# Two-layer transformer forward pass with recurrent mixer, attention and top-2 expert routing

A Trainium2 kernel in Tile, and a series of changes to it. Each change is traced through the code, then its result is given.

The kernel keeps the residual `h` in SBUF and runs a recurrent mixer beside latent attention, a feed-forward block, a second attention layer and a mixture of eight experts. Most weights arrive by DMA and are used in pieces of at most 1024 columns; ScalarE and VectorE, in `First` with a helper engine, split each into a high and a low F32R part in the three-slot tags `whi` and `wlo`, and TensorE accumulates the products of the parts in PSUM. Routing takes the top two experts per token on VectorE, breaking ties by expert number. The tokens of each expert are gathered through 0/1 selection matrices, and the work of small experts after a `gate_up` is deferred through `after` and `tick`. Tile orders the work by data dependencies and by slots, `in_order` adds manual edges, and a `tc.If(rv > 0)` block reruns the experts with large capacity.

## The inputs

The reference program's inputs, by name, type and shape:

~~~text
x: float32 [1, 256, 1024]
norm_mix_0: float32 [1024]
w_in_0: float32 [1024, 2208]
shift_mu_0: float32 [1792]
rw_w0_0: float32 [512]
rw_w2_0: float32 [64, 512]
rw_a0_0: float32 [512]
rw_a2_0: float32 [64, 512]
rw_g2_0: float32 [128, 512]
rw_kk_0: float32 [512]
rw_ka_0: float32 [512]
rw_rk_0: float32 [8, 64]
rw_lnx_g_0: float32 [512]
rw_lnx_b_0: float32 [512]
mla_qnorm_0: float32 [256]
mla_wuq_0: float32 [256, 768]
mla_kvnorm_0: float32 [128]
mla_wukv_0: float32 [128, 1024]
w_out_0: float32 [1024, 1024]
norm_ffn_0: float32 [1024]
ffn_wg_0: float32 [1024, 2816]
ffn_wu_0: float32 [1024, 2816]
ffn_wd_0: float32 [2816, 1024]
norm_mix_1: float32 [1024]
w_in_1: float32 [1024, 3080]
fox_bf_1: float32 [8]
w_out_1: float32 [1024, 1024]
norm_ffn_1: float32 [1024]
router_1: float32 [1024, 8]
moe_wg_1: float32 [8, 1024, 3584]
moe_wu_1: float32 [8, 1024, 3584]
moe_wd_1: float32 [8, 3584, 1024]
final_norm: float32 [1024]
~~~

## The kernel

This version passes the check below. Parts that the changes do not touch are left out, as marked.

~~~python
import math
from contextlib import ExitStack, contextmanager
import numpy as np
import concourse.bass as bass
import concourse.tile as tile
from concourse import mybir
from concourse.bass import ds
F32 = mybir.dt.float32
F32R = mybir.dt.float32r
BF = mybir.dt.bfloat16
I32 = mybir.dt.int32
I16 = mybir.dt.int16
U8 = mybir.dt.uint8
AF = mybir.ActivationFunctionType
OP = mybir.AluOpType
AX = mybir.AxisListType
PSUM = bass.MemoryType.PSUM
S = 256
D = 1024
NH = 8
DFF = 2816
NFB = DFF // 128
NE = 8
DE = 3584
NFC = DE // 512
CDEC = -math.exp(-0.5)
NEG = -1.0e30
NWRAW = 6
# ... lines 29 to 31 left out
AHEAD = 2
PRE = 2
PLACE = (0, 4, 1, 5, 2, 6, 3, 7)
KIND = "LSLSLSLS"
NLARGE = 4
# ... lines 37 to 48 left out
    def rope(dim):
        inv = (f(10000.0) ** (-np.arange(0, dim, 2, dtype=f) / f(dim))).astype(f)
        ang = np.arange(S, dtype=f)[:, None] * inv[None, :]
        co, si = np.cos(ang), np.sin(ang)
        r = np.concatenate([co, co, -si, si], 1).reshape(2, 128, 2 * dim)
        return np.ascontiguousarray(r.transpose(1, 0, 2).reshape(128, 4 * dim)).astype(f)
# ... lines 55 to 68 left out
_CST, _CSL, _CSK, _MSK = _consts()
def _offsets(c):
    r, o = {}, 0
    for k, v in c.items():
        r[k] = (o, v.shape[1])
        o += v.shape[1]
    return r, o
_COFF, NCST = _offsets(_CST)
_LOFF, NCSL = _offsets(_CSL)
_KOFF, NCSK = _offsets(_CSK)
_VOFF = {}
# ... lines 80 to 83 left out
NVEC = _o
def build(tc, I, out, dbg=None, upto=99):
    with ExitStack() as es:
        _build(tc, tc.nc, es, I, out, dbg or {}, upto)
def _build(tc, nc, es, I, out, dbg, upto):
    const = es.enter_context(tc.tile_pool(name="const", bufs=1))
    wraw = es.enter_context(tc.tile_pool(name="wraw", bufs=NWRAW))
    whl = es.enter_context(tc.tile_pool(name="whl", bufs=3))
    small = es.enter_context(tc.tile_pool(name="small", bufs=2))
    def left(stack, name, bufs):
        return stack.enter_context(tc.tile_pool(name=name, bufs=bufs, reuse_waits="tile"))
    def right(stack, name, bufs):
        return stack.enter_context(tc.tile_pool(name=name, bufs=bufs, side="right", reuse_waits="tile"))
    big = {}
    def set_big(stack, bufs):
        big[0] = left(stack, "big", bufs)
    def b4(shape, name, dt=F32):
        return big[0].tile(shape, dt, name=name, tag="b4")
    banks = {}
    def set_banks(stack, **counts):
        banks.clear()
        for t, n in counts.items():
            banks[t] = stack.enter_context(tc.tile_pool(name="ps_" + t, bufs=n, space=PSUM, reuse_waits="tile"))
    def ps(shape, name, tag="ps"):
        return banks[tag].tile(shape, F32, name=name, tag=tag)
    @contextmanager
    def in_order(start=None):
# ... lines 111 to 114 left out
        for i in traced[start:]:
            if i.engine in (mybir.EngineType.PE, mybir.EngineType.Activation, mybir.EngineType.DVE):
                if i.engine in prev:
                    tc.add_manual_dep(i, prev[i.engine], mybir.DependencyInfo(
                        mybir.DependencyClass.NoSync, mybir.DependencyReason.DATA), reason="in order")
                prev[i.engine] = i.name
    def dump(name, ap):
        if name in dbg:
            nc.sync.dma_start(dbg[name], ap)
    def load_pieces(src, n, piece, mid=None):
        raws = []
        for j in range(0, n, piece):
            raw = wraw.tile([128, 1024], F32, name="raw", tag="raw")
# ... lines 128 to 133 left out
    def stream(src, n, piece=1024):
        raws = load_pieces(src, n, piece)
        def split(i):
            return split_raw(raws[i])
        return split
    def split_raw(raw):
        w = raw.shape[-1]
        hi = whl.tile([128, 1024], F32R, name="whi", tag="whi")
        lo = whl.tile([128, 1024], F32R, name="wlo", tag="wlo")
        split_to(hi[:, :w], lo[:, :w], raw)
        return hi[:, :w], lo[:, :w]
    def split_to(hi, lo, src):
        nc.scalar.copy(out=hi, in_=src)
        nc.vector.tensor_tensor(out=lo, in0=src, in1=hi.bitcast(F32), op=OP.subtract)
    def mm3(o, a, b, start, stop):
        nc.tensor.matmul(o, lhsT=a[0], rhs=b[0], start=start, stop=False)
        nc.tensor.matmul(o, lhsT=a[1], rhs=b[0], start=False, stop=False)
        nc.tensor.matmul(o, lhsT=a[0], rhs=b[1], start=False, stop=stop)
    h = const.tile([128, 2, D], F32, name="h")
    xv = I["x"].rearrange("(t p) d -> p t d", p=128)
    nc.sync.dma_start(h[:, 0], xv[:, 0])
    ident = const.tile([128, 128], F32, name="ident")
    csk = const.tile([128, NCSK], F32, name="csk")
    before = ExitStack()
    es.enter_context(before)
    bconst = before.enter_context(tc.tile_pool(name="bconst", bufs=1))
    vec = bconst.tile([128, NVEC], F32, name="vec")
    csl = bconst.tile([128, NCSL], F32, name="csl")
    def gain(k, n=D, t=None, o=0, eng=None):
        g = t if t is not None else b4([128, D], "gain")
        src = I[k]
        (eng or nc.gpsimd).dma_start(g[:, o:o + n],
                                     bass.AP(tensor=src.tensor, offset=src.offset, ap=[[0, 128], [1, n]]))
        return g
    def C(k):
        for offs, t in ((_COFF, cst), (_LOFF, csl), (_KOFF, csk)):
            if k in offs:
                o, n = offs[k]
                return t[:, o:o + n]
    def V(k, j):
        o, n = _VOFF[k]
        return vec[:, o + j:o + j + 1]
    pair_ = const.tile([128, 2], F32, name="eps")
    eps, dummy = pair_[:, 0:1], pair_[:, 1:2]
    nc.vector.memset(eps, 1e-6)
    def preload(func, after=None):
        after = eps if after is None else after.bitcast(F32)
        nc.scalar.activation(dummy, after, func, bias=eps, scale=0.0)
    preload(AF.Sqrt)
    rw = const.tile([128, 8, NE], F32, name="router")
    nc.gpsimd.dma_start(rw, I["router"].rearrange("(k p) e -> p k e", p=128))
    trib, onesb = (const.tile([128, 128], BF, name=n) for n in ("trib", "onesb"))
    iota = const.tile([128, 128], I16, name="iota")
    identb, causb = (bconst.tile([128, 128], BF, name=n) for n in ("identb", "causb"))
    def late_consts(pool):
        nc.sync.dma_start(csl, I["csl"])
        nc.sync.dma_start(csk, I["csk"])
        t = pool.tile([128, 6, 64], F32, name="T")
# ... lines 192 to 199 left out
        def __init__(self, n, name, alloc):
            self.t = [(alloc([128, 4, S], name + "h", F32R), alloc([128, 4, S], name + "l", F32R))
                      for _ in range(-(-n // 4))]
        def __call__(self, k, s=slice(None)):
            hi, lo = self.t[k // 4]
            return hi[:, k % 4, s], lo[:, k % 4, s]
        def four(self, q, s=slice(None)):
            hi, lo = self.t[q]
            return hi[:, :, s], lo[:, :, s]
    def tok(tb):
        return slice(tb * 128, (tb + 1) * 128)
    half = (slice(0, 512), slice(512, 1024))
    def rsqrt(y, x, t):
        nc.vector.tensor_scalar(t.bitcast(I32), x.bitcast(I32), 1, None, op0=OP.logical_shift_right)
        nc.vector.tensor_scalar(y.bitcast(I32), t.bitcast(I32), -1.0, float(0x5F3759DF), op0=OP.mult, op1=OP.add)
        for _ in range(3):
            nc.vector.scalar_tensor_tensor(t, y, -0.5, y, op0=OP.mult, op1=OP.mult)
            nc.vector.tensor_tensor(out=t, in0=t, in1=x, op=OP.mult)
            nc.vector.scalar_tensor_tensor(y, t, 1.5, y, op0=OP.add, op1=OP.mult)
    def rstd(tb, junk, mid=None):
        ss = small.tile([128, 2], F32, name="ss", bufs=4)
# ... lines 221 to 226 left out
        rs = small.tile([128, 1], F32, name="rs", bufs=4)
# ... lines 228 to 232 left out
        def __init__(self, g, t, alloc=None):
            self.g, self.t = g, t
            self.u = alloc and Blocks(8, "u", alloc)
        def rstd(self, tb):
            self.rs = rstd(tb, self.t[tb])
        def scale(self, tb, q):
            c = half[q]
            nc.vector.scalar_tensor_tensor(self.t[tb][:, c], h[:, tb, c], self.rs, self.g[:, c],
                                           op0=OP.mult, op1=OP.mult)
        def transpose(self, tb, q, tag="ps"):
            pt = ps([128, 4, 128], "pt", tag)
            for k in range(4):
                kb = 4 * q + k
                nc.tensor.transpose(pt[:, k, :], self.t[tb][:, kb * 128:(kb + 1) * 128], ident)
            return pt
        def block(self, tb, q, tag="ps"):
            hi, lo = self.u.four(q, tok(tb))
            split_to(hi, lo, self.transpose(tb, q, tag))
    class First:
        def __init__(self, src, n, help_, mid=None):
            self.n, self.w, self.help = n, {}, help_
            self.raws = load_pieces(src, 8 * n, 2 * n, mid)
        def split(self, i):
            raw, n = self.raws[i], self.n
            hi = whl.tile([128, 1024], F32R, name="whi", tag="whi")[:, :2 * n]
            lo = whl.tile([128, 1024], F32R, name="wlo", tag="wlo")[:, :2 * n]
            nc.scalar.copy(out=hi, in_=raw)
            for eng, c in ((nc.vector, slice(0, n)), (self.help, slice(n, 2 * n))):
                eng.tensor_tensor(out=lo[:, c], in0=raw[:, c], in1=hi[:, c].bitcast(F32), op=OP.subtract)
            self.w[i] = hi, lo
# ... lines 263 to 273 left out
    def ring_gain(k):
        return gain(k, t=wraw.tile([128, D], F32, name="raw", tag="raw"))
    def norm_tiles(stack, t=None):
        up = right(stack, "u", 4)
        if t is None:
            tp = right(stack, "un", 2)
            t = [tp.tile([128, D], F32, name="un") for _ in range(2)]
        return t, lambda s, n, d: up.tile(s, d, name="u", tag="u")
# ... lines 282 to 317 left out
    def attention(att, qT, kT, vtok, scale, res, tags):
        tS, tP, tO = tags
        sums = att.tile([128, 2, NH], F32, name="sums")
        ri = att.tile([128, 2, NH], F32, name="ri")
        y = [b4([128, NH, 64], "yt") for _ in range(2)]
        for hh in range(NH):
            j = hh % 4
            if j == 0:
                O = ps([128, 2, 4, 64], "O", tO)
# ... lines 327 to 333 left out
            mx = att.tile([128, 2], F32, name="mx")
            nc.vector.tensor_reduce(mx[:, 0:1], sc[:, 0:128], axis=AX.X, op=OP.max)
            nc.vector.tensor_reduce(mx[:, 1:2], sc[:, 128:384], axis=AX.X, op=OP.max)
            nm = att.tile([128, 2], F32, name="nm")
            nc.vector.tensor_scalar(nm, mx, -scale, None, op0=OP.mult)
            P = att.tile([128, 384], F32, name="P")
# ... lines 340 to 347 left out
            PT = att.tile([128, 384], F32, name="PTs")
# ... lines 349 to 400 left out
    def tok_step(acc, u, w, n, i, tb):
        for k in range(2):
            kb = 2 * i + k
            c = slice(k * n, (k + 1) * n)
            mm3(acc[tb], u(kb, tok(tb)), (w[0][:, c], w[1][:, c]), kb == 0, kb == 7)
# ... lines 406 to 430 left out
    def run(*gens):
        gens = list(gens)
        while gens:
            for g in list(gens):
                if next(g, "end") == "end":
                    gens.remove(g)
    def first_steps(gen, n):
        for _ in range(n):
            next(gen)
            yield
    def spread(gen, every, fill):
        for n, _ in enumerate(gen):
            if n % every == every - 1:
                next(fill, None)
        run(fill)
    def chain(*gens):
        for g in gens:
            yield from g
# ... lines 449 to 458 left out
    with ExitStack() as l0:
        set_banks(l0, ps=4, pp0=2, pp1=2)
        lc = left(l0, "l0const", 1)
        cst = lc.tile([128, NCST], F32, name="cst")
        cmask = lc.tile([128, 6, 64], U8, name="cmask")
# ... lines 464 to 470 left out
        def b1(name, w=S):
            return ch.tile([128, w], F32, name=name, tag="b1")
# ... lines 473 to 477 left out
        N = Norm(g0, [b4([128, D], "un") for _ in range(2)], b4)
# ... lines 479 to 489 left out
        omu = rp.tile([128, 14], F32, name="omu")
        mo = _VOFF["mu"][0]
        nc.vector.tensor_scalar(omu, vec[:, mo:mo + 14], -1.0, 1.0, op0=OP.mult, op1=OP.add)
        oka = rp.tile([128, 4], F32, name="oka")
        ko = _VOFF["ka"][0]
        nc.vector.tensor_scalar(oka, vec[:, ko:ko + 4], -1.0, 1.0, op0=OP.mult, op1=OP.add)
        rmask = rp.tile([128, S], F32, name="rmask")
        nc.gpsimd.memset(rmask, 1.0)
        nc.gpsimd.memset(rmask.rearrange("p (c t) -> p c t", t=64)[:, :, 0:1], 0.0)
        def c4(ap):
            return ap.rearrange("p (c t) -> p c t", t=64)
        def shift(b, acc, dst):
            t = b1("sh")
            nc.gpsimd.memset(t[:, 0:1], 0.0)
            nc.scalar.activation(t[:, 1:S], acc[:, 0:S - 1], AF.Copy, scale=V("mu", b))
            nc.vector.scalar_tensor_tensor(dst, acc, omu[:, b:b + 1], t, op0=OP.mult, op1=OP.add)
# ... lines 506 to 510 left out
        def lora(w, x):
            a = ps([128, S], "lo")
            nc.tensor.matmul(a, lhsT=w, rhs=x, start=True, stop=True)
            return a
# ... lines 515 to 525 left out
        def gates():
            for b in range(4):
                sg[b], aa[b] = b1("sg"), b1("aa")
                for w, dst, v in ((0, sg[b], "w0"), (1, aa[b], "a0")):
                    a = lora(wl2[:, w, b * 128:(b + 1) * 128], z["wa", 0])
                    nc.scalar.activation(dst, a, AF.Sigmoid, bias=V(v, b))
        def out_gates():
            for b in range(4):
                gg[b] = b1("gg")
                nc.vector.tensor_copy(gg[b], lora(wg2[:, b * 128:(b + 1) * 128], z["g", 0]))
        def decay(b):
            L = b1("L")
            nc.vector.tensor_tensor_scan(L, rmask, sg[b], 0.0, op0=OP.mult, op1=OP.add)
            Pt[b] = rp.tile([128, 260], F32, name=f"Pt{b}")
# ... lines 540 to 544 left out
        def keys(bs):
# ... lines 546 to 550 left out
            n2 = rt.tile([128, 3, 2, 2, 2], F32, name="rn")
# ... lines 552 to 574 left out
        def blockdiag(name, n=1, bufs=2):
            t = rt.tile([128, n, 4, 128], F32, name=name, bufs=bufs)
            nc.gpsimd.memset(t[0:64, :, :, 64:128], 0.0)
            nc.gpsimd.memset(t[64:128, :, :, 0:64], 0.0)
            return t
        halves = (slice(0, 64), slice(64, 128))
        def pair(p):
# ... lines 582 to 584 left out
            KR = rt.tile([128, 4, 2, 64], F32, name="KR")
# ... lines 586 to 598 left out
            G = [rt.tile([128, 2, 4, 128], F32, name=f"G{w}") for w in range(2)]
# ... lines 600 to 610 left out
            U = rt.tile([128, 4, 128], F32, name="U")
            nc.gpsimd.tensor_copy(U, ident[:, None, :].to_broadcast([128, 4, 128]))
            def part(x, lv, w):
                return x.rearrange("p c (b h m) -> p c b h m", h=2, m=1 << lv)[:, :, :, w, :]
            def packed(x, lv):
                return x.rearrange("p c (b m) -> p c b m", m=1 << lv)
            def take(lv, src):
                mk = cmask[:, lv, :].rearrange("p (b m) -> p b m", m=1 << lv)[:, None]
                nc.vector.copy_predicated(part(U, lv, 1), mk.to_broadcast([128, 4, 64 >> lv, 1 << lv]), src)
            take(0, part(An, 0, 1))
            X = rt.tile([128, 4, 128], F32, name="X")
            nc.gpsimd.memset(X, 0.0)
            T = rt.tile([128, 4, 128], F32, name="T")
            nc.gpsimd.memset(T, 0.0)
            tk = [rt.tile([128, 4, 128], F32, name=f"tok{w}") for w in range(2)]
# ... lines 626 to 636 left out
            for lv in range(1, 6):
                for g in range(4) if lv < 5 else (0, 2):
                    s = slice(32 * g, 32 * (g + 1))
                    nc.vector.transpose(T[s, :, s], U[s, :, s])
                yield
                g = ps([128, 4, 128], "X", pp)
                for c in range(4):
                    nc.tensor.matmul(g[:, c, :], lhsT=An[:, c, :], rhs=T[:, c, :], start=True, stop=True)
                nc.scalar.copy(out=part(X, lv, 0), in_=part(g, lv, 0))
                yield
                g = ps([128, 4, 128], "dU", pp)
# ... lines 648 to 659 left out
            mv[p] = rt.tile([128, 4, 2], F32, name="mv")
            Sp = None
            for c in range(4):
# ... lines 663 to 666 left out
                W = rt.tile([128, 64], F32, name="W")
                nc.scalar.copy(out=W, in_=w_)
                yield
                a_ = ps([128, 64], "SA", pp)
                nc.tensor.matmul(a_, lhsT=U[:, c, :], rhs=W, start=True, stop=True)
                SA = rt.tile([128, 64], F32, name="SA")
                nc.scalar.activation(SA, a_, AF.Copy, scale=-1.0)
                yield
                if c < 3:
# ... lines 676 to 678 left out
                    Sn = rt.tile([128, 64], F32, name="S")
                    dec = Pv[:, c, 64:65]
                    if c:
                        SD = rt.tile([128, 64], F32, name="SD")
                        nc.gpsimd.tensor_scalar(SD, Sp, dec, None, op0=OP.mult)
                        nc.vector.scalar_tensor_tensor(Sn, s_, dec, SD, op0=OP.mult, op1=OP.add)
                    else:
                        nc.vector.tensor_scalar(Sn, s_, dec, None, op0=OP.mult)
                y_ = ps([128, 64], "Y", pp)
# ... lines 688 to 690 left out
                nc.tensor.matmul(y_, lhsT=G[0][:, 1, c, :], rhs=SA, start=False, stop=True)
                nc.scalar.copy(out=c4(Y[p])[:, c, :], in_=y_)
                bn = rt.tile([128, 6], F32, name="bn")
                nc.vector.bn_stats(bn, c4(Y[p])[:, c, :])
# ... lines 695 to 699 left out
        def finish(p, table=False):
# ... lines 701 to 703 left out
            st = rt.tile([128, 3, 4], F32, name="st")
            nc.vector.tensor_scalar(st[:, 0, :], mv[p][:, :, 1], 64e-5, None, op0=OP.add)
            if table:
                nc.scalar.activation(st[:, 2, :], st[:, 0, :], AF.Sqrt)
            nc.vector.tensor_tensor(out=Yc, in0=Yc, in1=mv[p][:, :, 0:1].to_broadcast([128, 4, 64]), op=OP.subtract)
            if table:
                nc.vector.reciprocal(st[:, 2, :], st[:, 2, :])
            else:
                rsqrt(st[:, 2, :], st[:, 0, :], st[:, 1, :])
            bd = blockdiag("KR")[:, 0]
# ... lines 714 to 716 left out
            yield
            g = ps([128, 4, 128], "yT", f"pp{p % 2}" if table else "ps")
            for c in range(4):
                nc.tensor.transpose(g[:, c, :], bd[:, c, :], ident)
# ... lines 721 to 726 left out
            hi, lo = ya[0](p)
            split_to(hi, lo, y_)
            yield
        lat_ = [b4([128, 3, S], "lath", F32R), b4([128, 3, S], "latl", F32R)]
        kr = rp.tile([128, 2, 32], F32, name="kr")
        lat = [rp.tile([128, 384], F32, name=f"lat{tb}") for tb in range(2)]
        yb = []
        def lat_sink(tb, acc):
            ss = small.tile([128, 3, 2], F32, name="mss")
# ... lines 736 to 740 left out
            for o, n, j in ((0, 256, 0), (256, 128, 1)):
                nc.vector.scalar_tensor_tensor(lat[tb][:, o:o + n], acc[:, o:o + n], rs[:, j:j + 1], gq[:, o:o + n],
                                               op0=OP.mult, op1=OP.mult)
            nc.scalar.copy(out=kr[:, tb, :], in_=acc[:, 384:416])
        def lat_T():
            for tb in range(2):
                pt = ps([128, 3, 128], "pt")
                for k in range(3):
                    nc.tensor.transpose(pt[:, k, :], lat[tb][:, k * 128:(k + 1) * 128], ident)
                split_to(lat_[0][:, :, tok(tb)], lat_[1][:, :, tok(tb)], pt)
                yield
        def mla():
            def lt(k, tb):
                return lat_[0][:, k, tok(tb)], lat_[1][:, k, tok(tb)]
            tab = C("rope32").rearrange("p (t d) -> p t d", t=2)
            qkT = {}
            def heads_T(w, src):
                for g in range(2):
                    t = qkT[w, g] = b4([128, 4, S], "qkT")
                    for hp in range(2):
                        pt = ps([96, 2, 2, 128], "qkT")
                        for hh in range(2):
                            for tb in range(2):
                                nc.tensor.transpose(pt[:, hh, tb, :], src[tb][:, 4 * g + 2 * hp + hh, :], ident)
                        (nc.scalar.copy if hp % 2 else nc.vector.tensor_copy)(
                            out=t[0:96, 2 * hp:2 * hp + 2, :], in_=pt.rearrange("p h t n -> p h (t n)"))
                        yield
# ... lines 768 to 770 left out
            for tb in range(2):
                qf = q_[tb].rearrange("p h d -> p (h d)")
                for o, n in ((0, 512), (512, 256)):
                    a = ps([128, n], "mq")
                    for k in range(2):
                        mm3(a, lt(k, tb), (uq[k][0][:, o:o + n], uq[k][1][:, o:o + n]), k == 0, k == 1)
                    nc.scalar.copy(out=qf[:, o:o + n], in_=a)
                rope(b1, q_[tb][:, :, 64:96], q_[tb][:, :, 64:96], tab, 32, tb, NH)
                yield
# ... lines 780 to 783 left out
            for tb in range(2):
                for g in range(2):
                    a = ps([128, 4, 128], "mk")
                    s = slice(g * 512, (g + 1) * 512)
                    mm3(a.rearrange("p h d -> p (h d)"), lt(2, tb), (ukh[:, s], ukl[:, s]), True, True)
                    nc.scalar.copy(out=k_[tb][:, 4 * g:4 * g + 4, 0:64], in_=a[:, :, 0:64])
                    nc.vector.tensor_copy(vt[:, tb, 4 * g:4 * g + 4, :], a[:, :, 64:128])
                kp = b1("kp", 32).rearrange("p (h d) -> p h d", h=1)
# ... lines 792 to 794 left out
            yield from heads_T(1, k_)
            yield from attention(att, lambda hh, tb: qkT[0, hh // 4][0:96, hh % 4, tok(tb)],
                                 lambda hh, n: qkT[1, hh // 4][0:96, hh % 4, 0:n],
                                 lambda sb, hh: vt[:, sb, hh, :], 96 ** -0.5, yb, ("ps", "ps", "ps"))
        w0s = I["w_in_0"]
        preload(AF.Sigmoid, N.rs)
# ... lines 801 to 828 left out
        def lockstep(pairs, *fills):
            pairs = list(pairs)
            n = 0
            while pairs:
                for g in list(pairs):
                    if next(g, "end") == "end":
                        pairs.remove(g)
                for fill, start in fills:
# ... lines 837 to 841 left out
        def sqrt_table():
            preload(AF.Sqrt, yb[0](3)[0][:, 0:1])
            yield
        def y_ba(k, *a):
            return ya[0](k - 4, *a) if k > 3 else yb[0](k, *a)
        hook = []
        out_ = down_proj(I["w_out_0"], 8, y_ba, None, "ps", hook, 3)
        lockstep((pair(2), pair(3)), (fill, 0), (chain(finish(0), finish(1)), 10),
                 (chain(first_steps(out_, 3), sqrt_table()), 22))
        mark = len(nc.cur_bb.bb.instructions)
        end = [finish(2, True), finish(3, True)]
        with in_order(mark):
            for step in "ffoooofofofofo":
                if step == "o":
                    next(out_, None)
                else:
                    next(end[0], None)
                    end.reverse()
        for n, y in (("ya", ya[0]), ("yb", yb[0])):
            dump(n + "h", y.t[0][0].bitcast(F32))
# ... lines 862 to 865 left out
        N = Norm(ring_gain("norm_ffn_0"), *norm_tiles(u0))
# ... lines 867 to 870 left out
    with ExitStack() as l0:
# ... lines 872 to 875 left out
        hid = Blocks(NFB, "hid", lambda s, n, d: hp_.tile(s, d, name=n, tag="hid"))
        held = {}
        def gu_tok_sink(i):
            def sink(tb, acc):
                if i == 0:
                    sgt = held[tb] = hw.tile([128, 512], F32, name="sgt")
                    nc.scalar.activation(sgt, acc, AF.Silu)
                    return
                hm = hw.tile([128, 512], F32, name="hm")
# ... lines 885 to 888 left out
                hi, lo = hid.four(0, tok(tb))
                split_to(hi, lo, pt)
            return sink
        def gu_sink(j, acc):
# ... lines 893 to 895 left out
            sgt = hw.tile([128, S], F32, name="sgt")
            nc.scalar.activation(sgt, held[0], AF.Silu)
            hm = hw.tile([128, S], F32, name="hm")
            nc.vector.tensor_tensor(out=hm, in0=sgt, in1=acc, op=OP.mult)
            hi, lo = hid(4 + j // 2)
            split_to(hi, lo, hm)
        with in_order(mark):
            first.run(N, gu_tok_sink(0), "acc")
# ... lines 904 to 909 left out
        def a8(shape, name, dt=F32):
            return a8p.tile(shape, dt, name=name, tag="a8")
        l1 = ExitStack()
        es.enter_context(l1)
        t = unp.tile([128, 2, D], F32, name="un")
        N = Norm(ring_gain("norm_mix_1"), *norm_tiles(l1, [t[:, tb] for tb in range(2)]))
# ... lines 916 to 928 left out
    with l1:
# ... lines 930 to 934 left out
        qz = [mp.tile([128, NH, S], F32, name="qz0"), a8([128, NH, S], "qz1")]
        kz = mp.tile([128, NH, S], F32, name="kz")
        kT = kv1[:, 0]
        vts = [mp.tile([128, 2, NH, 64], F32, name="v0"), kv1[:, 1].rearrange("p a b -> p (a b)").rearrange(
# ... lines 939 to 968 left out
        def q_sink(j, acc):
            nc.scalar.copy(out=qz[0][0:64, 2 * j, :], in_=acc[0:64])
            nc.scalar.copy(out=qz[0][64:128, 2 * j + 1, :], in_=acc[64:128])
        def k_sink(j, acc):
            nc.vector.tensor_copy(kz[0:64, 2 * j, :], acc[0:64])
            nc.vector.tensor_copy(kz[64:128, 2 * j + 1, :], acc[64:128])
        def v_sink(i):
            def sink(tb, acc):
                nc.scalar.copy(out=vts[i][:, tb].rearrange("p h v -> p (h v)"), in_=acc)
            return sink
        def attend(i, res):
            return attention(att, lambda hh, tb: qz[i][:, hh, tok(tb)],
                             lambda hh, n: kT[:, hh // 2, 0:n] if i else kz[:, hh, 0:n],
                             lambda sb, hh: vts[i][:, sb, hh, :], 0.125, res, ("S", "P", "O"))
        tab = C("rope64").rearrange("p (t d) -> p t d", t=2)
        def qk_sink(w):
            def sink(tb, acc):
                rr = rr_.tile([128, NH, 64], F32, name="rr")
                rope(lambda n, w: rr_.tile([128, w], F32, name=n, bufs=3), rr,
                     acc.rearrange("p (h d) -> p h d", d=64), tab, 64, tb, NH)
                rf = rr.rearrange("p h d -> p (h d)")
                def turned():
                    pt = ps([128, 4, 128], "pt")
                    for k in range(4):
                        nc.tensor.transpose(pt[:, k, :], rf[:, k * 128:(k + 1) * 128], ident)
                    t = tok(tb)
                    if w:
                        nc.scalar.copy(out=kT[:, :, t], in_=pt)
                    else:
                        zz = qz[1].rearrange("p (j i) s -> p j i s", i=2)
                        nc.scalar.copy(out=zz[0:64, :, 0, t], in_=pt[0:64])
                        nc.scalar.copy(out=zz[64:128, :, 1, t], in_=pt[64:128])
                due.append(turned)
            return sink
        ring = [wraw0] * NRAW0
        def load(src, eng=None):
            p = ring.pop(0)
            ring.append(p)
            if p is wraw:
                return stream(src, 2048)
            raw = a8([128, 2048], "mraw") if p is a8p else p.tile([128, 2048], F32, name="mraw", tag="mraw")
            (eng or nc.sync).dma_start(raw, src)
            return lambda i: split_raw(raw[:, i * 1024:(i + 1) * 1024])
        early = []
        def load_early():
            early.append(load(I["moe"][0, 0, len(early)]))
# ... lines 1015 to 1029 left out
    hook = []
    out_ = down_proj(I["w_out_1"], 8, lambda k, *a: yd[0](k - 4, *a) if k > 3 else yc[0](k, *a), AF.Sqrt, "ps", hook)
    spread(attend(1, yd), 8, first_steps(out_, 8))
    for n, y in (("yc", yc[0]), ("yd", yd[0])):
        dump(n + "h", y.t[0][0].bitcast(F32))
        dump(n + "l", y.t[0][1].bitcast(F32))
    t = unp.tile([128, 2, D], F32, name="un")
    N = Norm(ring_gain("norm_ffn_1"), [t[:, tb] for tb in range(2)])
# ... lines 1038 to 1042 left out
    rt = rtp.tile([128, 2, 5, NE], F32, name="route")
    L, m, rank, comb, gm = (rt[:, :, i] for i in range(5))
    mb = rtp.tile([128, 2, NE], BF, name="mb")
    overi = rtp.tile([128, 1], I32, name="overi")
    byt = rtp.tile([128, 3, NE], F32, name="byt")
    cnt, place, room = (byt[:, i] for i in range(3))
    rank_t, comb_t, first_, which = L, m, gm[:, 0], gm[:, 1]
    idx = rtp.tile([128, NE], I32, name="idx")
    junk = ps([128, 512], "junk", "P")
    scales = {}
    cmp3 = whl.tile([128, 1024], F32R, name="whi", tag="whi").bitcast(F32)[:, 0:3 * NE * NE].rearrange(
        "p (w i j) -> p w i j", w=3, i=NE)
    cmp_ = cmp3[:, 0:2]
    def lower(t):
        nj, ni = (C("number")[:, None, :], C("number")[:, :, None])
        nc.vector.tensor_tensor(out=t, in0=nj.to_broadcast([128, NE, NE]), in1=ni.to_broadcast([128, NE, NE]), op=OP.is_lt)
    def turn(tb, q, copy):
        pt = ps([128, 4, 128], "pt", "S")
        for k in range(4):
            nc.tensor.transpose(pt[:, k, :], h[:, tb, (4 * q + k) * 128:(4 * q + k + 1) * 128], ident)
        copy(out=tT[:, tb, 4 * q:4 * q + 4], in_=pt)
    def logits(tb, ks):
        for kb in ks:
            nc.tensor.matmul(lg[tb][:, 0, :], lhsT=tT[:, tb, kb, :], rhs=rw[:, kb, :], start=kb == 0, stop=kb == 7)
    def gained(tb):
        for c in half:
            nc.gpsimd.tensor_tensor(out=N.t[tb][:, c], in0=h[:, tb, c], in1=N.g[:, c], op=OP.mult)
    def scaled(tb):
        for c in half:
            nc.scalar.activation(N.t[tb][:, c], N.t[tb][:, c], AF.Copy, scale=scales[tb])
        if tb:
            preload(AF.Silu, scales[tb])
    def top2(tb, between=None):
        l = L[:, tb]
        if tb == 0:
            lower(cmp3[:, 2])
        nc.vector.tensor_copy(l, lg[tb][:, 0, :])
        lj, li = l[:, None, :].to_broadcast([128, NE, NE]), l[:, :, None].to_broadcast([128, NE, NE])
        nc.vector.tensor_tensor(out=cmp_[:, 0], in0=lj, in1=li, op=OP.is_gt)
        nc.vector.tensor_tensor(out=cmp_[:, 1], in0=lj, in1=li, op=OP.is_equal)
        if between is not None:
            between()
        nc.vector.tensor_tensor(out=cmp_[:, 1], in0=cmp_[:, 1], in1=cmp3[:, 2], op=OP.mult)
        nc.vector.tensor_reduce(m[:, tb], cmp_.rearrange("p w i j -> p i w j"), axis=AX.XY, op=OP.add)
        nc.vector.tensor_scalar(mb[:, tb], m[:, tb], 1.5, None, op0=OP.is_lt)
    def slots(tb, r):
        nc.vector.scalar_tensor_tensor(rank[:, tb], mb[:, tb], -1024.0, r, op0=OP.mult, op1=OP.add)
    def slots1():
        scales[1] = rstd(1, junk, lambda: scaled(0))
        def between():
            nc.vector.reciprocal(scales[1], scales[1])
            scaled(1)
# ... lines 1095 to 1106 left out
    def gates():
        nc.vector.tensor_reduce(gm[:, :, 0], L, axis=AX.X, op=OP.max)
        nc.vector.tensor_tensor(out=comb, in0=L, in1=gm[:, :, 0:1].to_broadcast([128, 2, NE]), op=OP.subtract)
        for tb in range(2):
            nc.scalar.activation(comb[:, tb], comb[:, tb], AF.Exp, scale=scales[tb])
        yield
        preload(AF.Silu, comb[:, 0, 0:1])
        nc.vector.tensor_tensor(out=comb, in0=comb, in1=mb, op=OP.mult)
        nc.vector.tensor_reduce(gm[:, :, 1], comb, axis=AX.X, op=OP.add)
        nc.vector.reciprocal(gm[:, :, 1], gm[:, :, 1])
        nc.vector.tensor_tensor(out=comb, in0=comb, in1=gm[:, :, 1:2].to_broadcast([128, 2, NE]), op=OP.mult)
        yield
        yield from turns()
    def sq8(ap):
        return ap.rearrange("p (i j) -> p i j", i=NE)
    def turns():
        nc.vector.tensor_copy(first_, cnt)
        nc.vector.tensor_scalar(first_[:, 0:1], cnt[:, 0:1], 1024.0, None, op0=OP.add)
        t = mt.tile([128, 256], F32, name="sel", bufs=1)
        cmp_ = t[:, 0:128].rearrange("p (w i j) -> p w i j", w=2, i=NE)
        turn_of = sq8(t[:, 128:192])
        lower(sq8(t[:, 192:256]))
        cj, ci = first_[:, None, :].to_broadcast([128, NE, NE]), first_[:, :, None].to_broadcast([128, NE, NE])
        nc.vector.tensor_tensor(out=cmp_[:, 0], in0=cj, in1=ci, op=OP.is_gt)
        nc.vector.tensor_tensor(out=cmp_[:, 1], in0=cj, in1=ci, op=OP.is_equal)
        yield
        nc.vector.tensor_tensor(out=cmp_[:, 1], in0=cmp_[:, 1], in1=sq8(t[:, 192:256]), op=OP.mult)
        nc.vector.tensor_reduce(place, cmp_.rearrange("p w i j -> p i w j"), axis=AX.XY, op=OP.add)
        nc.vector.tensor_tensor(out=turn_of, in0=place[:, None, :].to_broadcast([128, NE, NE]),
                                in1=C("place")[:, :, None].to_broadcast([128, NE, NE]), op=OP.is_equal)
        yield
        nc.vector.tensor_tensor(out=cmp_[:, 0], in0=turn_of, in1=C("number")[:, None, :].to_broadcast([128, NE, NE]), op=OP.mult)
        nc.vector.tensor_reduce(which, cmp_[:, 0], axis=AX.X, op=OP.add)
        nc.vector.tensor_copy(idx, which)
        yield
        for dst, src in ((rank_t, rank), (comb_t, comb)):
            nc.vector.tensor_tensor(out=cmp_, in0=turn_of[:, None].to_broadcast([128, 2, NE, NE]),
# ... lines 1144 to 1147 left out
        nc.vector.tensor_scalar(room, room, 64.0, None, op0=OP.add)
        nc.vector.tensor_tensor(out=first_, in0=cnt, in1=room, op=OP.subtract)
        nc.vector.tensor_reduce(overi, first_, axis=AX.X, op=OP.max)
        for s in range(1, NE):
# ... lines 1152 to 1156 left out
    def experts(kinds, late=None, hook=None):
        X, SEL = {}, {}
        side = [iter(())]
        last = len(kinds) - 1
        deferred = []
        def after(n, f):
            deferred.append([n, f])
        def tick():
            for d in list(deferred):
                d[0] -= 1
                if d[0] == 0:
                    deferred.remove(d)
                    d[1]()
        def weights(e, fc, j):
            if late is None or e == 0:
                return I["moe"][e, fc, j]
            return I["moe"][ds(turn_reg[e], 1), fc, j].rearrange("o p n -> (o p) n")
        def col(e, w):
            t = (rank, comb) if late is None or e == 0 else (rank_t, comb_t)
            return lambda tb: t[w][:, tb, e:e + 1]
        def dispatch(e, late=None):
            large = kinds[e] == "L"
            sel = mt.tile([128, 2, 128], F32, name="sel", bufs=1)
            rk = col(e, 0)
            def pick(tb):
                if large:
                    nc.vector.tensor_scalar(sel[:, tb, :], iota, rk(tb), None, op0=OP.is_equal)
                else:
                    nc.vector.tensor_scalar(sel[:, tb, :].rearrange("p (a b) -> p a b", a=2),
                                            iota[:, None, 0:64].to_broadcast([128, 2, 64]), rk(tb), None,
                                            op0=OP.is_equal)
            def gather(q, k, tb):
                c = slice((4 * q + k) * 128, (4 * q + k + 1) * 128)
                nc.tensor.matmul(pts[q][:, k, :], lhsT=N.t[tb][:, c], rhs=sel[:, tb, :],
                                 start=tb == 0 and (k == 0 or late is None), stop=tb == 1 and (k == 3 or late is None))
# ... lines 1192 to 1196 left out
            x = X[e] = mo.tile([128, 2, 8, 128], F32R, name="x")
            if not large:
                X[e] = x[:, 0]
                pt = ps([128, 8, 64], "xT")
                for kb in range(8):
# ... lines 1202 to 1204 left out
                    if kb % 2:
                        yield
                split_to(x[:, 0, :, 0:64], x[:, 0, :, 64:128], pt)
                yield
            else:
                if late is not None:
                    next(late)
# ... lines 1212 to 1219 left out
                for q in range(2):
# ... lines 1221 to 1223 left out
                    for k in range(4):
# ... lines 1225 to 1227 left out
                        if k == 1:
                            yield
                    split_to(x[:, 0, 4 * q:4 * q + 4], x[:, 1, 4 * q:4 * q + 4], pt)
                    yield
            pt = ps([128, 2, 128], "selT")
            for tb in range(2):
                nc.tensor.transpose(pt[:, tb, :], sel[:, tb, :], ident)
            sT = SEL[e] = mt.tile([128, 2, 128], F32R, name="sT")
            nc.scalar.copy(out=sT, in_=pt)
            yield
        units = [(0, 0, j) for j in range(4)]
# ... lines 1239 to 1247 left out
        def load_unit(eng=None):
            sp = load(weights(*units.pop(0)), eng)
            raws.extend((sp, i) for i in range(2))
        def run_ahead(n=1 + AHEAD):
            while len(ready) < n and (raws or units):
                if not raws:
                    load_unit()
                    if not units:
                        gf[0] = gain("final_norm", t=wraw.tile([128, D], F32, name="raw", tag="raw"), eng=nc.sync)
                sp, i = raws.pop(0)
                ready.append(sp(i))
        def piece():
            run_ahead()
            return ready.pop(0)
        def mm2(o, a, b, start, stop):
            nc.tensor.matmul(o, lhsT=a, rhs=b[0], start=start, stop=False)
            nc.tensor.matmul(o, lhsT=a, rhs=b[1], start=False, stop=stop)
        def gate_up(e, fc):
# ... lines 1266 to 1268 left out
            for w in range(2):
                a = ps([128, 512], "gu", "gu")
                for i in range(4):
                    wh, wl = piece()
                    for k in range(2):
                        kb = 2 * i + k
                        c = slice(k * 512, (k + 1) * 512)
                        if large:
                            mm3(a, (X[e][:, 0, kb, :], X[e][:, 1, kb, :]), (wh[:, c], wl[:, c]), kb == 0, kb == 7)
                        else:
                            mm2(a, X[e][:, kb, :], (wh[:, c], wl[:, c]), kb == 0, kb == 7)
                    tick()
                    next(side[0], None)
                acc.append(a)
                if not large:
                    t = sums[w] = mt.tile([128, 512], F32, name=("msg", "mhl")[w], **({} if w else {"bufs": 1}))
                    after(1, lambda t=t, a=a: nc.scalar.copy(out=t, in_=a))
            end = (e, fc) == (last, NFC - 1)
            if not large:
                return fold(sums, end)
            sgt = mt.tile([128, 512], F32, name="msg", bufs=1)
            nc.scalar.activation(sgt, acc[0], AF.Silu)
            if end:
                preload(AF.Sqrt)
            nc.vector.tensor_tensor(out=sgt, in0=sgt, in1=acc[1], op=OP.mult)
            return sgt
        def fold(sums, end):
            H = mt.tile([128, 4, 128], F32R, name="mhh")
            t = mt.tile([128, 512], F32, name="mhl").rearrange("p (w f t) -> p w f t", w=2, f=4)
            pt = []
            def turned():
                pt.append(ps([128, 2, 4, 64], "hT", "hT"))
                for w in range(2):
                    for f in range(4):
                        nc.tensor.matmul(pt[0][:, w, f, :], lhsT=sums[w][:, f * 128:(f + 1) * 128], rhs=C("fold"),
                                         start=True, stop=True)
            def silu():
                nc.scalar.activation(t[:, 0], pt[0][:, 0], AF.Silu)
                if end:
                    preload(AF.Sqrt)
                nc.vector.tensor_tensor(out=t[:, 1], in0=t[:, 0], in1=pt[0][:, 1], op=OP.mult)
            after(2, turned)
            after(3, silu)
            after(4, lambda: split_to(H[:, :, 0:64], H[:, :, 64:128], t[:, 1]))
            return H
        def hidden_T(sgt):
            pt = ps([128, 4, 128], "hT", "hT")
            for f in range(4):
                nc.tensor.transpose(pt[:, f, :], sgt[:, f * 128:(f + 1) * 128], ident)
            hi = mt.tile([128, 4, 128], F32R, name="mhh")
            lo = mt.tile([128, 4, 128], F32R, name="mhl")
            split_to(hi, lo, pt)
            return hi, lo
        def down(e, fc, hd, Y, nx, every=0):
            large = kinds[e] == "L"
            turn = nx is not None and kinds[e if fc + 1 < NFC else e + 1] == "L"
            for f in range(4):
                wh, wl = piece()
                if turn and f == (3 if (e, fc) != (last, NFC - 2) else 2):
                    nx = hidden_T(nx)
                for q in range(2):
                    c = half[q]
                    start, stop = fc == 0 and f == 0, fc == NFC - 1 and f == 3
                    if large:
                        mm3(Y[q], (hd[0][:, f, :], hd[1][:, f, :]), (wh[:, c], wl[:, c]), start, stop)
                    else:
                        mm2(Y[q], hd[:, f, :], (wh[:, c], wl[:, c]), start, stop)
                    if every:
# ... lines 1337 to 1339 left out
        def combine(e, Y):
            yh, yl = mo.tile([128, D], F32R, name="yh"), mo.tile([128, D], F32R, name="yl")
            for q in range(2):
                c = half[q]
                split_to(yh[:, c], yl[:, c], Y[q])
                yield
                if q == 0:
# ... lines 1347 to 1367 left out
        hd = gate_up(0, 0)
        def turned():
            nonlocal hd
            yield
            hd = hidden_T(hd)
        side[0] = turned()
        for e in range(len(kinds)):
            Y = [ps([128, 512], "Y", "Y") for _ in range(2)]
            for fc in range(NFC):
                if fc + 1 < NFC:
                    nx = gate_up(e, fc + 1)
                elif e < last:
                    nx = gate_up(e + 1, 0)
                else:
                    nx = None
                swap = fc == NFC - 2 and e < last
# ... lines 1384 to 1399 left out
    for n, step in enumerate(out_):
# ... lines 1401 to 1408 left out
        if step is None and n == last + 2:
            for q in range(2):
                turn(0, q, nc.scalar.copy)
    gained(1)
    if PRE > 1:
        next(moe)
    def keep_warm(n):
        t = ps([128, 512], "warm", "ps")
        for _ in range(n):
            nc.tensor.matmul(t, lhsT=onesb, rhs=onesb[:, None, :].to_broadcast([128, 4, 128]), start=True, stop=True)
    logits(0, range(4))
    keep_warm(1)
    turn(1, 0, nc.scalar.copy)
    turn(1, 1, nc.vector.tensor_copy)
    keep_warm(1)
# ... lines 1424 to 1442 left out
    def final():
        ot = [wraw.tile([128, D], F32, name="raw", tag="raw") for _ in range(2)]
        for tb in range(2):
            r = small.tile([128, 1], F32, name="rf", bufs=4)
# ... lines 1447 to 1457 left out
    with tc.If(rv > 0):
        for tb in range(2):
            nc.vector.tensor_tensor(out=rank[:, tb], in0=rank[:, tb], in1=room, op=OP.subtract)
        run(experts("L" * NE))
        final()
# ... lines 1463 to 1466 left out
def _cols(w, m=128):
    k, n = w.shape
    return w.reshape(k // 128, 128, n // m, m).transpose(1, 2, 0, 3).reshape(128, -1)
def _rows(w):
    k, n = w.shape
    return w.reshape(k // 128, 128, n).transpose(1, 0, 2).reshape(128, -1)
# ... lines 1473 to 1486 left out
    def put(k, v, n):
        o = _VOFF[k][0]
        vec[:, o:o + n] = v.reshape(n, 128).T
# ... lines 1490 to 1516 left out
def kernel(**inputs):
# ... lines 1518 to 1521 left out
    I = {k: nc.dram_tensor(f"in_{k}", v.shape, mybir.dt.from_np(v.dtype), kind="ExternalInput").ap()
         for k, v in arrays.items()}
    out = nc.dram_tensor("out", (S, D), F32, kind="ExternalOutput").ap()
# ... lines 1525 to 1529 left out
~~~

## The check

Each version is built for the chip and then run in the instruction-level simulator with its race detector on. The run must end, and the outputs must be finite and agree with the reference within bounds. A version can fail by a data race (a PSUM bank conflict among them), a semaphore race, a deadlock, NaN or inf, wrong values, a read of memory that it has not written, or a refusal by the build. The simulator fills memory that was never written with NaN and refuses most reads of bytes that still belong to an earlier tile. Tile gives a tile its slot at its first write; tiles of one tag take their slots in the order in which the code first writes them, while other ready work may be reordered; a deadlock over slots is found when the kernel is built.

## Change 1, to the kernel above

~~~diff
--- before.py
+++ after.py
@@ -1306,10 +1306,14 @@
                 nc.scalar.activation(t[:, 0], pt[0][:, 0], AF.Silu)
                 if end:
                     preload(AF.Sqrt)
+            def times():
                 nc.vector.tensor_tensor(out=t[:, 1], in0=t[:, 0], in1=pt[0][:, 1], op=OP.mult)
-            after(2, turned)
-            after(3, silu)
-            after(4, lambda: split_to(H[:, :, 0:64], H[:, :, 64:128], t[:, 1]))
+            def high():
+                nc.scalar.copy(out=H[:, :, 0:64], in_=t[:, 1])
+            def low():
+                nc.vector.tensor_tensor(out=H[:, :, 64:128], in0=t[:, 1], in1=H[:, :, 0:64].bitcast(F32), op=OP.subtract)
+            for n, f in zip((2, 3, 3, 4, 4) if end else (3, 5, 6, 7, 8), (turned, silu, times, high, low)):
+                after(n, f)
             return H
         def hidden_T(sgt):
             pt = ps([128, 4, 128], "hT", "hT")
~~~

The change splits the deferred work of `fold` into five functions, `turned`, `silu`, `times`, `high` and `low`, with one set of tick counts for `end` and another otherwise. Two things are to be checked: whether `turned` reads `sums[0]` before the next tile takes the single `msg` buffer, and whether `high` and `low` have both written `H` before `down` passes it to `mm2`, in either set.

`gate_up` calls `tick()` after each of its 2 × 4 pieces, and `fold` runs after the eighth tick. Without `end`, `turned` fires on tick 3 after that, behind the `after(1, ...)` copy that fills `sums[1]`. The next `msg` tile of a small unit is filled by an `after(1, ...)` queued once four pieces of the next `gate_up` have ticked, so no earlier than tick 5; a large unit writes `sgt` after all eight. The matmuls that read `sums[0]` are thus issued before the single buffer's next write.

`down` takes `nx`, so an iteration runs its `gate_up` first, and `hd` dates from the `gate_up` before that. Those eight ticks are enough for `silu` at 5, `times` at 6, `high` at 7 and `low` at 8, each after its producer, and `H` is complete when `down` begins.

Only `(last, NFC - 1)` has no `gate_up` after it, and there `end` is true. `tick` fires entries in list order, so 2, 3, 3, 4, 4 issue Silu, preload, multiply, copy and subtract on the ticks and in the order of the kernel above, which passes.

Verdict: it passes the check.

Result: the version passed the check.

## Change 2, to the kernel above

~~~diff
--- before.py
+++ after.py
@@ -1125,7 +1125,6 @@
         t = mt.tile([128, 256], F32, name="sel", bufs=1)
         cmp_ = t[:, 0:128].rearrange("p (w i j) -> p w i j", w=2, i=NE)
         turn_of = sq8(t[:, 128:192])
-        lower(sq8(t[:, 192:256]))
         cj, ci = first_[:, None, :].to_broadcast([128, NE, NE]), first_[:, :, None].to_broadcast([128, NE, NE])
         nc.vector.tensor_tensor(out=cmp_[:, 0], in0=cj, in1=ci, op=OP.is_gt)
         nc.vector.tensor_tensor(out=cmp_[:, 1], in0=cj, in1=ci, op=OP.is_equal)
~~~

The change removes the call `lower(sq8(t[:, 192:256]))` from `turns` and leaves the later instructions as they are. Two things are to be checked: whether `t`, whose first write is now the `is_gt` into `cmp_[:, 0]`, still takes its `sel` slot in the order the code requires, and whether `t[:, 192:256]` holds the comparison of expert numbers when it is multiplied into `cmp_[:, 1]`.

`t` is a `sel` tile of `mt` with `bufs=1`. Between the removed call and the `is_gt` into `cmp_[:, 0]` stand only Python views, with no `yield` and no other `sel` write. The `is_gt` reads `first_`, which two VectorE instructions above fill from `cnt` without touching `t`. The tile therefore takes the one slot at the same point among the `sel` tiles, and this place holds.

`cmp_` covers columns 0:128 of `t` and `turn_of` covers 128:192. Columns 192:256 had one writer, the removed `lower(sq8(t[:, 192:256]))`. After the first `yield`, the multiplication into `cmp_[:, 1]` still takes `sq8(t[:, 192:256])` as `in1`.

The slot is shared with the `sel` of `dispatch`, 2 × 128 = 256 columns wide. `col` lets expert 0 select by `rank` without `turns`, and its `sel[:, 1, 64:128]` lies on exactly those bytes. The multiplication reads 64 columns that `t` never wrote and that still belong to an earlier `sel`. The damage is real: on the diagonal `is_equal` gives 1, so stale selection values enter `place`.

Verdict: it reads memory that it has not written, or goes out of bounds.

Result: the version read memory that it had not written, or went out of bounds.

~~~text
RuntimeError: Attempt to read data for sbuf tensor sel_6472 (id: 993) accessed memory that's potentially conflicting with
  - sel_5974 (line 1178, 
~~~

## Change 3, to the kernel above

~~~diff
--- before.py
+++ after.py
@@ -1074,8 +1074,6 @@
             preload(AF.Silu, scales[tb])
     def top2(tb, between=None):
         l = L[:, tb]
-        if tb == 0:
-            lower(cmp3[:, 2])
         nc.vector.tensor_copy(l, lg[tb][:, 0, :])
         lj, li = l[:, None, :].to_broadcast([128, NE, NE]), l[:, :, None].to_broadcast([128, NE, NE])
         nc.vector.tensor_tensor(out=cmp_[:, 0], in0=lj, in1=li, op=OP.is_gt)
~~~

The change removes from `top2` the call `lower(cmp3[:, 2])` that was made when `tb == 0`. Two things are to be checked: whether `cmp3[:, 2]` holds the comparison of expert numbers when `top2` multiplies it into `cmp_[:, 1]`, and whether the `whi` tile behind `cmp3`, whose first write is now the `is_gt` into `cmp_[:, 0]`, still takes its slot in the order the code requires.

`cmp3` is 3 × 64 columns of a `whi` tile. In `top2`, `is_gt` writes `cmp_[:, 0]`, columns 0:64, and `is_equal` writes `cmp_[:, 1]`, columns 64:128. Columns 128:192, `cmp3[:, 2]`, were written by the removed `lower(cmp3[:, 2])`; the other call of `lower` writes a `sel` tile. Yet `top2` still multiplies `cmp3[:, 2]` into `cmp_[:, 1]`.

The three `whi` slots have carried weight pieces before this: `split_raw` takes `whi` from `whl`, and `split_to` fills its columns up to `w`, 1024 for a whole piece. Whatever slot `cmp3` receives, columns 128:192 hold the high parts of an earlier piece, and the multiplication in the first `top2` reads bytes that still belong to that tile. On a chip the diagonal, where `is_equal` gives 1, would add weight values to `m`.

The slot order itself holds. Between the removed call and the `is_gt` the one instruction is `nc.vector.tensor_copy(l, lg[tb][:, 0, :])`, which writes `L`, so `cmp3` is first written at the same place among the `whi` tiles. Its third block is what lacks a writer.

Verdict: it reads memory that it has not written, or goes out of bounds.

Result: the version read memory that it had not written, or went out of bounds.

~~~text
RuntimeError: Attempt to read data for sbuf tensor whi_5803 (id: 876) accessed memory that's potentially conflicting with
  - whi_5841 (line 141, 
~~~
